# A change to a kernel

A Trainium2 kernel in raw Bass. Each change is traced through the code before it is run; then its result is given, and at the end why.

## The inputs

From the reference program:

~~~python
D_MODEL = 1024
BATCH = 1
SEQ = 256
DEPTH = 2
MIX_WIDTH = D_MODEL
HALF_W = MIX_WIDTH // 2
HEAD_DIM = 64
A_HEADS = HALF_W // (2 * HEAD_DIM)
A_QK_W = A_HEADS * 2 * HEAD_DIM
A_V_W = A_HEADS * 2 * HEAD_DIM
B_HEADS = HALF_W // HEAD_DIM
B_W = B_HEADS * HEAD_DIM
IDX_HEADS = 8
IDX_DIM = 32
DSA_TOPK = 256
C_HEADS = HALF_W // HEAD_DIM
C_W = C_HEADS * HEAD_DIM
MOBA_BLOCK = 256
MOBA_TOPK = 3
S5_GROUP_CH = 16
S5_GROUPS = HALF_W // S5_GROUP_CH
S5_STATE = 64
S5_W = S5_GROUPS * S5_GROUP_CH
ROPE_THETA = 500000.0
ROT_HEAD = HEAD_DIM // 4
ROT_IDX = IDX_DIM // 4
Q_BLOCK = 128
MOBA_QBLOCK = 64
N_GROUPS = 4
EXPERTS_PER_GROUP = 8
N_EXPERTS = N_GROUPS * EXPERTS_PER_GROUP
TOPK_FINE = 2
EXPERT_FF = 512
MOE_BLOCK = 128
NORM_EPS = 1e-6
N_EVEN = (DEPTH + 1) // 2
N_ODD = DEPTH // 2
EVEN_SPLIT = (A_QK_W, A_QK_W, A_V_W, B_W, B_W, B_W, IDX_HEADS * IDX_DIM, IDX_DIM, IDX_HEADS)
EVEN_IN = sum(EVEN_SPLIT)
ODD_SPLIT = (C_W, C_W, C_W, S5_W)
ODD_IN = sum(ODD_SPLIT)
~~~

The reference program's inputs, by name, type and shape:

~~~text
x: float32 [1, 256, 1024]
c: float32 [1, 1024]
ada_w: float32 [2, 1024, 6144]
ada_b: float32 [2, 6144]
moe_wg: float32 [2, 1024, 4]
moe_bg: float32 [2, 4]
moe_we: float32 [2, 1024, 32]
moe_be: float32 [2, 32]
moe_w1: float32 [2, 32, 1024, 512]
moe_w3: float32 [2, 32, 1024, 512]
moe_w2: float32 [2, 32, 512, 1024]
ev_w_in: float32 [1, 1024, 3368]
ev_w_out: float32 [1, 1024, 1024]
a_qn: float32 [1, 64]
a_kn: float32 [1, 64]
a_lq1: float32 [1, 64]
a_lk1: float32 [1, 64]
a_lq2: float32 [1, 64]
a_lk2: float32 [1, 64]
a_subln: float32 [1, 128]
b_qn: float32 [1, 64]
b_kn: float32 [1, 64]
b_idx_kn: float32 [1, 32]
od_w_in: float32 [1, 1024, 2048]
od_w_out: float32 [1, 1024, 1024]
c_qn: float32 [1, 64]
c_kn: float32 [1, 64]
s5_lam_re: float32 [1, 32, 64]
s5_lam_im: float32 [1, 32, 64]
s5_b_re: float32 [1, 32, 64, 16]
s5_b_im: float32 [1, 32, 64, 16]
s5_c_re: float32 [1, 32, 16, 64]
s5_c_im: float32 [1, 32, 16, 64]
s5_d: float32 [1, 32, 16]
s5_log_dt: float32 [1, 32]
s5_glu_w: float32 [1, 512, 512]
s5_glu_b: float32 [1, 512]
~~~

## The kernel

This version passes the check below. Parts that the changes do not touch are left out, as marked.

~~~python
from contextlib import ExitStack
import concourse.bass as bass
from concourse import mybir
F32 = mybir.dt.float32
I32 = mybir.dt.int32
ALU = mybir.AluOpType
ACT = mybir.ActivationFunctionType
AX = mybir.AxisListType.X
P = 128
D = 1024
KD = D // P
TOK = 256
TT = TOK // P
LAYERS = 2
NE, NG, EPG = 32, 4, 8
# ... lines 16 to 20 left out
HD = 64
# ... lines 22 to 31 left out
RING = 6
SLOT = 4096
IN0_ORDER = [6, 3, 4, 0, 1, 5, 2]
IN1_ORDER = [3, 0, 1, 2]
# ... lines 36 to 42 stand in the diff
N_MIX1 = N_MOE[0] + 3 * 32
N_ALL = N_MOE[1] + 3 * 32
def n_of(l, *what):
    return LOADS0.index(what) if l == 0 else N_MIX1 + LOADS1.index(what)
def stream():
    slot, fill, old, last, count = [], [], [], {}, [0] * RING
    for n in range(N_ALL):
        s = n % RING
        count[s] += 1
        slot.append(s)
        fill.append(count[s])
        old.append(last.get(s))
        last[s] = n
    return slot, fill, old
SLOT_OF, FILL_OF, OLD_OF = stream()
# ... lines 58 to 64 stand in the diff
    order = [(0, 0), (0, 1)]
    for e in range(1, NE):
        order += [(e, 0), (e, 1), (e - 1, 2)]
# ... lines 68 to 70 left out
def const_layout():
    at, n = {}, 0
# ... lines 73 to 75 left out
        at[name] = (n, n + w)
# ... lines 77 to 79 left out
def build(nc, a, cst_d, out_d):
    ctx = ExitStack()
    with ctx:
        def sb(name, shape, dt=F32):
            return ctx.enter_context(nc.sbuf_tensor(name, shape, dt))
        def sem(name):
            return ctx.enter_context(nc.semaphore(name))
        ring = sb("ring", [P, RING, SLOT])
        cst = sb("cst", [P, CONST_W])
        xT = sb("xT", [P, KD, TOK])
        hT = sb("hT", [P, KD, TOK])
        htok = sb("htok", [P, TT, D])
        modrow = sb("modrow", [P, 512])
        brow = sb("brow", [48 * LAYERS, P])
        modb = sb("modb", [P, LAYERS, 48])
        modc = sb("modc", [P, LAYERS, 48])
        crep = sb("crep", [P, KD, 32])
# ... lines 97 to 117 stand in the diff
        wt = sb("wt", [P, TT, PADE])
        cnti = sb("cnti", [P, LAYERS], I32)
        WORK = 14336
        work = sb("work", [P, WORK])
        def C(name):
            lo, hi = CONST_AT[name]
            return cst[:, lo:hi]
        ident, ones, tri = C("ident"), C("ones"), C("tri")
        class Carve:
            def __init__(self, at=0):
                self.at = at
            def __call__(self, *dims):
# ... lines 130 to 134 left out
                assert self.at <= WORK, self.at
# ... lines 136 to 139 left out
                return ap
        prow = work[0:1, 0:PROWS]
        c = Carve(TT * EV_IN)
# ... lines 143 to 153 stand in the diff
        at0 = c.at
        sqs = c(16, HD)
        c.at = at0
# ... lines 157 to 160 left out
        relu_sb = [htok[:, u_, :].rearrange("p (a b) -> p a b", a=4) for u_ in range(2)]
        c.at = TT * EV_IN + 16 * TOK
        PT = c(2, 4, P)
        c = Carve()
        z1 = c(TT, OD_QKV)
        uT = c(4, TOK)
        tmp16_1 = c(2, 16, 16)
# ... lines 168 to 180 stand in the diff
        Sd = c(4, GE * CH)
        Sw = c(4, GE * CH)
        SwT = c(2, 2, TOK)
# ... lines 184 to 188 left out
        ph = c(2, 2, TOK)
# ... lines 190 to 214 left out
        A4 = ctx.enter_context(nc.psum_tensor("A4", [P, 4, 512], F32))
        B4, B5, B6, B7 = (ctx.enter_context(nc.psum_tensor(f"B{i}", [P, 512], F32)) for i in (4, 5, 6, 7))
        TRB = [B6, B7]
        OB = [B4, B5]
        slot_full = [sem(f"slot_full{i}") for i in range(RING)]
        slot_used = sem("slot_used")
        in_cst, in_x, in_c, in_par, in_late = sem("in_cst"), sem("in_x"), sem("in_c"), sem("in_par"), sem("in_late")
        in_brow, par_rows, par_ready = sem("in_brow"), sem("param_rows"), sem("params_ready")
        s_dve, s_act, s_pool = sem("dve_chain"), sem("act_chain"), sem("pool_chain")
        x_tr = sem("x_transposed")
        x_ev = sem("output_rows")
        c_exp, c_silu, c_tr, c_ready = sem("c_exp"), sem("c_silu"), sem("c_transposed"), sem("c_ready")
        ada_done = sem("ada_rows_done")
        sq_ready, ssq_done, var_ready, sd_ready, h_ready = (sem(n) for n in ("sq_ready", "ssq_done", "var_ready", "sd_ready", "h_ready"))
        proj_done, z_ready = sem("proj_done"), sem("z_ready")
        ms_ready, sq_root = sem("ms_ready"), sem("sq_root")
        tr_done, tr_ev = sem("tr_done"), sem("tr_evacuated")
        qk_ready = sem("qk_ready")
        idx_s, idx_relu, idx_acc_s = sem("idx_logits"), sem("idx_relu"), sem("idx_accumulated")
        score, score_read, negmax, expd, attn_ready = (sem(n) for n in ("score", "score_read", "negmax", "exp_done", "attn_ready"))
        pv_done, o_ready = sem("pv_done"), sem("o_ready")
        wout_done, x_upd = sem("wout_done"), sem("x_updated")
        lam_s, lam_e = sem("lam_sums"), sem("lam_exps")
        logit_done, route_d, route_e, mask_ready, rank_done = (sem(n) for n in (
            "logit_done", "route_diff", "route_exp", "mask_ready", "rank_done"))
        class MoeSems:
            def __init__(self, tag):
                def own(name):
                    return sem(name + tag)
# ... lines 244 to 258 left out
        more_full = [[sem(f"more_full{l}_{m}") for m in range(3)] for l in range(LAYERS)]
        ranks_down = [sem(f"ranks_lowered{l}") for l in range(LAYERS)]
        cnt_ready = sem("chunks_counted")
        more_over = sem("more_steps_over")
        out_s = sem("out_written")
        p5_tr, p5_dt, p5_arg, p5_sc, p5_bt, p5_lam = (sem(n) for n in ("s5_lam_T", "s5_dt", "s5_arg", "s5_sincos", "s5_bt_in", "s5_turns"))
# ... lines 265 to 270 stand in the diff
        def slot(n):
            return SLOT_OF[n]
        def fills(n):
            return 16 * FILL_OF[n]
        def used_after(n):
            if n < N_MIX1:
                return n + 1
            return N_MOE[0] + sum(what[0] != "tab" for what in LOADS1[:n - N_MIX1 + 1])
# ... lines 279 to 284 left out
        def slot4(n):
            return ring[:, slot(n), :].rearrange("p (k n) -> p k n", k=4)
        L0_UNITS = [(1, b, t) for t in range(TT) for b in range(4)] + [(0, b, t) for t in range(TT) for b in range(4)]
        L1_UNITS = [(2, b, t) for t in range(TT) for b in range(4)]
        N0, N1 = len(L0_UNITS), len(L1_UNITS)
        LAG_PT, LAG_PV = 3, 4
        ADA1_COLS_AT = 1
# ... lines 292 to 298 stand in the diff
            if j == ADA1_COLS_AT:
                ORDER.append("ada1c0")
        ORDER += ["oB0", "oB1", "oA0", "oA1", "h0_0", "h0_1", "h0_2", "h0_3", "ada1r1", "ada1c1", "ada1r2", "ada1c2",
                  "C0", "C1", "C2", "C3"]
        ORDER += [f"p{N0 + j}" for j in range(N1)] + ["oC0", "oC1", "h1_0", "h1_1", "h1_2", "h1_3"]
        U = {name: u for u, name in enumerate(ORDER)}
# ... lines 305 to 307 left out
        def more_chunks(eng, l, body, before=None, after=None):
# ... lines 309 to 320 left out
        def _(sp):
            def slot_free(n):
# ... lines 323 to 325 left out
                for l in range(LAYERS):
                    if 0 <= old - N_MOE[l] < 3 * NE:
                        e, m = MOE_ORDER[old - N_MOE[l]]
# ... lines 329 to 335 stand in the diff
                slot_free(n)
                sp.dma_start(dst, src).then_inc(slot_full[slot(n)], 16)
            def load_mixer(l):
                w_in, w_out = (a["ev_w_in"], a["ev_w_out"]) if l == 0 else (a["od_w_in"], a["od_w_out"])
                for q, what in enumerate(LOADS0 if l == 0 else LOADS1):
                    n = q + (0, N_MIX1)[l]
                    if what[0] == "ada":
                        r, q4 = divmod(what[2], 4)
                        load(n, slot_rows(n), a["ada_w"][what[1], 256 * q4:256 * q4 + 256, 2048 * r:2048 * r + 2048]
                             .rearrange("(k p) n -> p k n", p=P))
                    elif what[0] == "in":
                        ch = (IN0_ORDER, IN1_ORDER)[l][what[1]]
                        w = min(512, EV_IN - 512 * ch) if l == 0 else 512
# ... lines 349 to 356 stand in the diff
                        load(n, slot4(n), w_out[0, 512 * what[1]:512 * what[1] + 512, :].rearrange("(k p) n -> p k n", p=P))
            def load_moe(l):
# ... lines 359 to 364 left out
                def more_loads(gb, i):
                    for j in range(GE):
                        for m, w in enumerate((w1, w3, w2)):
                            sp.wait_ge(more[l].y, gb * GE + (j + 1))
                            src = w[bass.ds(i * GE + (NE * l + j), 1)].rearrange("e p n -> p (e n)")
                            sp.dma_start(ring[:, slot(m), :], src).then_inc(more_full[l][m], 16)
                def ring_empty(c):
                    sp.wait_ge(main.y, NE * (l + 1) + 1)
                def ring_free(c):
                    sp.wait_ge(more[l].y, c * NE + (NE + 1))
                    sp.sem_inc(more_over, 1)
                more_chunks(sp, l, more_loads, before=ring_empty, after=ring_free)
            sp.dma_start(cst[:, :], cst_d).then_inc(in_cst, 16)
            sp.dma_start(htok[:, :, :], a["x"][0].rearrange("(t p) d -> p t d", p=P)).then_inc(in_x, 16)
# ... lines 379 to 382 left out
        def _(pe):
            def full(n):
                pe.wait_ge(slot_full[slot(n)], fills(n))
            units = [0]
            def pass_bank(name):
                u = units[0]
                assert ORDER[u] == name, (ORDER[u], name)
                units[0] += 1
                if u >= 2:
                    pe.wait_ge(tr_ev, u - 1)
                return TRB[u % 2]
            def tr_unit(name, parts, waits=()):
                for s, v in waits:
                    pe.wait_ge(s, v)
                bank = pass_bank(name)
# ... lines 398 to 400 left out
                ins.then_inc(tr_done, 1)
# ... lines 402 to 414 left out
            def ada_rows(l, r):
                bank = pass_bank(f"ada{l}r{r}")
                ada_part(bank, l, r, range(KD))
                pe.nop().then_inc(tr_done, 1)
# ... lines 419 to 434 left out
            def project0(ch, n, done):
                full(n)
                w = min(512, EV_IN - 512 * ch)
                for t in range(TT):
                    if done + t >= 2:
                        pe.wait_ge(z_ready, done + t - 1)
                    bank = OB[t]
# ... lines 442 to 477 left out
            def att_pv(base, j, s, b, t):
                pe.wait_ge(tr_ev, U[f"p{base + j}"] + 1)
# ... lines 480 to 502 left out
            def out_proj(l, cc):
# ... lines 504 to 507 left out
                for b in range(4):
                    for k in range(4):
                        for f in (2 * b, 2 * b + 1):
                            ins = pe.matmul(A4[:, b, TOK * (f % 2):TOK * (f % 2) + TOK],
                                            slot4(n)[:, k, P * f:P * f + P], hT[:, 4 * cc + k, :],
                                            start=(cc == 1 and k == 0 and f % 2 == 0), stop=(cc == 0 and k == 3),
                                            skip_group_check=True)
# ... lines 515 to 524 left out
            def moe(l):
# ... lines 526 to 597 left out
                pe.wait_ge(tr_ev, U[f"h{l}_3"] + 1)
# ... lines 599 to 644 left out
            pe.transpose(B4[:, 0:KD], ctmp[:, :], ident[0:KD, 0:KD]).then_inc(c_tr, 1)
            for t in range(TT):
                for h in range(2):
                    tr_unit(f"x{2 * t + h}", [htok[:, t, 512 * h + P * b:512 * h + P * b + P] for b in range(4)], [(in_x, 16)])
            for b in range(4):
                sum_squares(0, b)
            tr_unit("bias", [brow[:, :]], [(in_brow, 16)])
            parameter_rows()
# ... lines 653 to 658 stand in the diff
                    pe.wait_ge(idx_relu, 2)
                for half in range(2):
                    w = P * (t + 1)
                    for m in range(4):
                        ins = pe.matmul(A4[:, m, TOK * half:TOK * half + w], idxT[32 * m:32 * m + 32, half, P * t:P * t + P],
# ... lines 664 to 666 left out
            for q, ch in enumerate(IN0_ORDER):
# ... lines 668 to 671 left out
                if q == 2:
                    ada_columns(0, 1)
                    for t in range(TT):
                        tr_unit(f"idx{t}", [z0[:, t, 3072:3200], z0[:, t, 3200:3328], ikrep[:, t, :]], [(qk_ready, t + 1)])
                if q == 3:
                    pe.wait_ge(par_ready, 1)
# ... lines 678 to 688 stand in the diff
                            tr_unit(f"B{2 * t + h}", [z0[:, t, 1536 + 512 * h + P * b:1536 + 512 * h + P * b + P] for b in range(4)],
                                    [(qk_ready, 3 + t)])
                    index_logits(1)
            ada_rows(1, 0)
            for t in range(TT):
                for h in range(2):
                    tr_unit(f"A{2 * t + h}", [z0[:, t, 512 * h + P * b:512 * h + P * b + P] for b in range(4)], [(qk_ready, 5 + t)])
            pe.wait_ge(idx_relu, 4)
            pe.wait_ge(z_ready, 14)
            pe.wait_ge(tr_ev, U["A3"] + 1)
# ... lines 699 to 702 left out
            for s, name in ((1, "oB"), (0, "oA")):
                for t in range(TT):
                    tr_unit(f"{name}{t}", [htok[:, t, 512 * s + P * b:512 * s + P * b + P] for b in range(4)],
                            [(o_ready, 3 - 2 * s + t)])
                pe.wait_ge(tr_ev, U[f"{name}1"] + 1)
                out_proj(0, s)
            moe(0)
            for b in range(4):
                sum_squares(2, b)
            pe.wait_ge(h_ready, 6)
            pe.wait_ge(x_upd, 8)
            def s5_input(q4):
# ... lines 715 to 738 stand in the diff
                pe.wait_ge(z_ready, 14 + f)
                for k in range(KD):
                    ins = pe.matmul(B5[:, 0:TOK], slot8(n)[:, k, P * f:P * f + P], hT[:, k, :],
# ... lines 742 to 751 left out
            bank = pass_bank("ada1r1")
# ... lines 753 to 760 left out
            pe.nop().then_inc(tr_done, 1)
# ... lines 762 to 770 left out
            def gate(j):
# ... lines 772 to 785 left out
                pe.wait_ge(tr_ev, U["C3"] + 1)
            pe.wait_ge(tr_ev, U["C1"] + 1)
# ... lines 788 to 792 left out
            pe.wait_ge(tr_ev, U["oC1"] + 1)
            out_proj(1, 0)
            moe(1)
            for h in range(2):
                pe.wait_ge(x_upd, 12 + 2 * (h + 1))
                for t in range(TT):
                    bank = (B4, B5, B6, B7)[2 * h + t]
# ... lines 800 to 803 left out
        def _(dve):
            count = [0]
            def link(ins):
                count[0] += 1
                ins.then_inc(s_dve, 1)
                dve.wait_ge(s_dve, count[0])
            def tt(out, a0, a1, op):
                link(dve.tensor_tensor(out, a0, a1, op))
# ... lines 812 to 815 left out
            def tell(s, n=1):
                dve.nop().then_inc(s, n)
# ... lines 818 to 827 left out
            def add_bias(l, lo, hi, done):
                dve.wait_ge(tr_ev, U[done] + 1)
# ... lines 830 to 852 left out
            def rope(v, t, n, half, cn, sn, tmp):
                cc = C(cn).rearrange("p (t a) -> p t a", t=2)[:, t, :].unsqueeze(1).to_broadcast([P, n, 2 * half])
                ss = C(sn).rearrange("p (t a) -> p t a", t=2)[:, t, :].unsqueeze(1).to_broadcast([P, n, 2 * half])
                ta, tb = tmp[:, 0, 0:n, 0:2 * half], tmp[:, 1, 0:n, 0:2 * half]
# ... lines 857 to 871 left out
            def softmax_unit(base, j, s, b, t, buf, pr):
# ... lines 873 to 877 left out
                src = A4[:, 2 * (u % 2):2 * (u % 2) + 2, 0:w]
# ... lines 879 to 929 left out
            def route(l):
# ... lines 931 to 974 left out
                n_tok, n_more = small[:, 250:251], small[:, 251:252]
                link(dve.tensor_reduce(n_tok, B5[:, 2 * NE:3 * NE], AX, ALU.max))
                ts(n_more, n_tok, CH + 0.5, None, ALU.is_ge)
# ... lines 978 to 983 stand in the diff
                dbase, ebase, mbase = l * NP5 * GROUPS, l * NE, l * TT * GROUPS
                def matrices(sm, col, g, made):
                    io = C("iota").unsqueeze(1).to_broadcast([P, GE, CH])
                    for t in range(TT):
                        r = rankm[:, t, bass.ds(col, GE)].unsqueeze(2).to_broadcast([P, GE, CH])
                        dve.tensor_tensor(Sd[:, g, t, :].rearrange("p (e s) -> p e s", e=GE), io, r, ALU.is_equal).then_inc(sm.mat, 1)
# ... lines 990 to 995 left out
                def copy_dispatched(sm, g, part, before, bank=B4):
                    dve.wait_ge(sm.disp, before + 1)
                    dst = xgT[:, g, 2 * part:2 * part + 2, :] if part < 4 else SwT[:, g, :, :]
                    dve.tensor_copy(dst, bank[:, :].rearrange("p (a b) -> p a b", a=2)).then_inc(sm.disp_ev, 1)
# ... lines 1000 to 1034 left out
                def lower_ranks(c):
                    dve.tensor_scalar(rankm[:, :, :], rankm[:, :, :], float(CH), None, ALU.subtract).then_inc(ranks_down[l], 1)
# ... lines 1037 to 1055 left out
            dve.tensor_copy(crep[:, :, :], B4[:, 0:KD].unsqueeze(2).to_broadcast([P, KD, 32])).then_inc(c_ready, 1)
            dve.wait_ge(tr_ev, U["x3"] + 1)
            for b in range(4):
                square(b)
            dve.wait_ge(tr_ev, U["bias"] + 1)
            up = modb[:, :, :].rearrange("p l (w c) -> p (l w) c", w=2)[:, :, 8:16]
# ... lines 1062 to 1074 stand in the diff
                ik = z0[:, t, 3328:3360]
                tt(sqs[:, 0, 0:32], ik, ik, ALU.mult)
                ms = small[:, 0:1]
                link(dve.tensor_reduce(ms, sqs[:, 0, 0:32], AX, ALU.add))
# ... lines 1079 to 1082 left out
                rope(ik.unsqueeze(1), t, 1, 4, "ic", "is", tmp16)
                link(dve.tensor_copy(ikrep[:, t, :].rearrange("p (r d) -> p r d", r=4), ik.unsqueeze(1).to_broadcast([P, 4, 32])))
                tell(qk_ready)
            dve.wait_ge(lam_e, 1)
            tt(lamt[:, 4:5], lamt[:, 2:3], lamt[:, 3:4], ALU.subtract)
# ... lines 1088 to 1094 stand in the diff
            tt(q(TH), q(LIM), q(DT), ALU.mult)
            tt(q(ARG), q(LRE), q(DT), ALU.mult)
            ts(q(K), q(TH), 1.0 / TWO_PI, None, ALU.mult)
            ts(q(K), q(K), MAGIC, None, ALU.add)
            ts(q(K), q(K), -MAGIC, None, ALU.add)
            stt(q(TURN), q(K), -C1, q(TH), ALU.mult, ALU.add)
            stt(q(TURN), q(K), -C2, q(TURN), ALU.mult, ALU.add)
            ts(q(TURN), q(TURN), 1.0 / TWO_PI, None, ALU.mult)
            ts(q(TC), q(TURN), 0.25, None, ALU.add)
            for x in (TURN, TC):
                y = T1
                ts(q(T1), q(x), MAGIC, None, ALU.add)
                ts(q(T1), q(T1), -MAGIC, None, ALU.add)
                tt(q(x), q(x), q(T1), ALU.subtract)
            tell(p5_arg)
# ... lines 1110 to 1115 stand in the diff
            tt(q(DEN), q(T1), q(T2), ALU.add)
            link(dve.reciprocal(q(DEN), q(DEN)))
            tt(q(T1), q(ABR), q(LRE), ALU.mult)
            tt(q(T2), q(ABI), q(LIM), ALU.mult)
            tt(q(CRE), q(T1), q(T2), ALU.add)
            tt(q(CRE), q(CRE), q(DEN), ALU.mult)
            tt(q(T1), q(ABI), q(LRE), ALU.mult)
            tt(q(T2), q(ABR), q(LIM), ALU.mult)
            tt(q(CIM), q(T1), q(T2), ALU.subtract)
            tt(q(CIM), q(CIM), q(DEN), ALU.mult)
            cre = q(CRE).unsqueeze(2).to_broadcast([P, 16, 16])
            cim = q(CIM).unsqueeze(2).to_broadcast([P, 16, 16])
            tt(Bbar[:, 0], s5b[:, 0], cre, ALU.mult)
            tt(Btmp, s5b[:, 1], cim, ALU.mult)
            tt(Bbar[:, 0], Bbar[:, 0], Btmp, ALU.subtract)
# ... lines 1131 to 1140 stand in the diff
            def set_norm(s, zr, col):
                for t in range(TT):
                    dve.wait_ge(z_ready, zr - 1 + t)
                    norm_rope(z0[:, t, col:col + SETW].rearrange("p (h d) -> p h d", h=16), t, s, sqs, tmp16)
            set_norm(1, 6, 1536)
            for t in range(TT):
                w = P * (t + 1)
                acc = selb[:, t, 0:w]
                for u in range(2 * t, 2 * t + 2):
                    dve.wait_ge(idx_relu, u + 1)
                    for m in range(4):
                        h = 4 * (u % 2) + m
                        prev = C("cb2")[:, 2 * P - w:2 * P] if h == 0 else acc
                        stt(acc, relu_sb[u % 2][:, m, 0:w], z0[:, t, 3360 + h:3361 + h], prev, ALU.mult, ALU.add)
                    tell(idx_acc_s)
                m8 = small[:, 240:248]
                for _ in range(TOPK // 8):
                    link(dve.max(m8, acc))
                    link(dve.match_replace(acc, m8, acc, SENT))
# ... lines 1160 to 1167 stand in the diff
                    softmax_unit(0, j, *units[j], sc_sb, prob)
                if j - 1 >= 8:
                    combine_unit(j - 1, *units[j - 1][1:])
                if j in (3 + LAG_PV, 7 + LAG_PV):
                    out_rows(0, (j - 3 - LAG_PV) // 4, 1, j - LAG_PV + 1, 512)
            out_rows_a(0, 12)
            out_rows_a(1, 16)
            residual(0, 0)
# ... lines 1176 to 1216 stand in the diff
                    s5_rows(q4 - 1)
            def c_norm(t):
# ... lines 1219 to 1222 left out
            dve.wait_ge(y5_read, 4)
# ... lines 1224 to 1226 left out
            dve.tensor_tensor(w0, w0, y5, ALU.mult).then_inc(tanh_in, 1)
# ... lines 1228 to 1230 left out
            dve.tensor_tensor(gy, w0, y5, ALU.mult).then_inc(gy_ready, 1)
# ... lines 1232 to 1235 left out
            dve.tensor_tensor(hT[:, 4:8, :], gy, vv[:, 1], ALU.mult).then_inc(yo_ready, 1)
# ... lines 1237 to 1241 left out
            for h in range(2):
                for t in range(TT):
                    dve.wait_ge(x_tr, 2 * h + t + 1)
                    dve.tensor_copy(htok[:, t, 512 * h:512 * h + 512], (B4, B5, B6, B7)[2 * h + t][:, :]).then_inc(x_ev, 1)
        @block.scalar
        def _(act):
            count = [0]
            def link(ins):
                count[0] += 1
                ins.then_inc(s_act, 1)
                act.wait_ge(s_act, count[0])
# ... lines 1253 to 1260 left out
            def passed(name):
# ... lines 1262 to 1264 left out
                act.wait_ge(tr_done, u + 1)
                return TRB[u % 2]
            def tr_evac(name, dst, nb):
                src = passed(name)[:, 0:P * nb].rearrange("p (a b) -> p a b", a=nb)
                act.copy(dst, src).then_inc(tr_ev, 1)
            def ada_evac(l, what):
                if what[0] == "r":
                    act.copy(modrow[:, :], passed(f"ada{l}{what}")[:, :]).then_inc(tr_ev, 1)
                else:
                    r = int(what[1])
                    act.copy(modc[:, l, 16 * r:16 * r + 16].rearrange("p (g b) -> p g b", g=4),
                             passed(f"ada{l}{what}")[:, :].rearrange("p (b g x) -> p g b x", b=4, g=4)[:, :, :, 0]).then_inc(tr_ev, 1)
# ... lines 1277 to 1282 left out
            def att_exp(base, j, s, b, t, buf, pr):
# ... lines 1284 to 1286 left out
                if j >= 2:
                    act.wait_ge(tr_done, U[f"p{u - 2}"] + 1)
# ... lines 1289 to 1306 left out
            def moe(l):
                for h in range(2):
                    for t in range(TT):
                        src = passed(f"h{l}_{2 * h + t}")[:, :].rearrange("p (q k) -> p q k", k=KD)
                        act.copy(htok[:, t, :].rearrange("p (k q) -> p q k", k=KD)[:, 64 * h:64 * h + 64, :], src).then_inc(tr_ev, 1)
# ... lines 1312 to 1324 left out
                for q in range(NE + 1):
                    if q < NE:
                        silu(main, q, ebase + q)
                    if q:
# ... lines 1329 to 1337 stand in the diff
                            act.wait_ge(tab_out[b], 16 * (k // STAGED))
                        act.activation(piece, ph[:, v], ACT.Sin, scale=SIN_SCALE).then_inc(tab_done, 1)
                        act.wait_ge(tab_done, k + 2)
                        act.dma_start(tab_d[:, v, 2 * TOK * u:2 * TOK * u + 2 * TOK], piece.rearrange("p a b -> p (a b)")).then_inc(tab_out[b], 16)
                def more_experts(gb, i):
                    for j in range(GE):
                        e1 = gb * GE + j
# ... lines 1345 to 1352 left out
            act.copy(modb[:, :, :].rearrange("p l c -> p (l c)"), passed("bias")[:, 0:48 * LAYERS]).then_inc(tr_ev, 1)
# ... lines 1354 to 1356 left out
            def z_evac(q, t):
# ... lines 1358 to 1360 left out
                act.copy(z0[:, t, 512 * ch:512 * ch + w], OB[t][:, 0:w]).then_inc(z_ready, 1)
            def index_relu(u):
                t, half, w = u // 2, u % 2, P * (u // 2 + 1)
# ... lines 1364 to 1366 left out
                act.activation(relu_sb[u % 2][:, :, 0:w], A4[:, :, TOK * half:TOK * half + w], ACT.Relu).then_inc(idx_relu, 1)
            for q in range(7):
                for t in range(TT):
                    z_evac(q, t)
                if q == 0:
                    act.wait_ge(lam_s, 1)
                    act.activation(lamt[:, 2:4], lamt[:, 0:2], ACT.Exp).then_inc(lam_e, 1)
                    root(1, small[:, 0:1])
                    root(2, small[:, 0:1])
                if q == 1:
                    ada_evac(0, "r1")
                    act.copy(s5p[:, 0:2, :], passed("lam")[:, 0:32].rearrange("p (a b) -> p a b", a=2)).then_inc(tr_ev, 1)
                    act.activation(s5p[:, 2, :], logdt[:, :], ACT.Exp).then_inc(p5_dt, 1)
# ... lines 1380 to 1382 left out
                    act.activation(s5p[:, 10, :], s5p[:, 8, :], ACT.Sin, scale=SIN_SCALE).then_inc(p5_sc, 1)
                if q == 2:
                    ada_evac(0, "c1")
                    for t in range(TT):
                        tr_evac(f"idx{t}", idxT[:, 0:3, P * t:P * t + P], 3)
                    root(3, small[:, 0:16])
                    root(4, small[:, 0:16])
                if q == 3:
                    index_relu(0)
# ... lines 1392 to 1401 stand in the diff
                            tr_evac(f"B{2 * t + h}", qkT0[:, 8 + 4 * h:12 + 4 * h, P * t:P * t + P], 4)
                    index_relu(2)
                    index_relu(3)
                if q >= 5:
                    root(q, small[:, 0:16])
# ... lines 1407 to 1423 left out
            for f in range(4):
                act.wait_ge(proj_done, 15 + f)
                act.copy(uT[:, f, :], B5[:, 0:TOK]).then_inc(z_ready, 1)
# ... lines 1427 to 1435 left out
            for t in range(TT):
                if t:
                    act.wait_ge(tanh_in, 1)
                    act.activation(vv[:, 0], vv[:, 0], ACT.Tanh, scale=GELU_C).then_inc(tanh_out, 1)
# ... lines 1440 to 1454 left out
            for h in range(2):
                for t in range(TT):
                    act.wait_ge(x_ev, 2 * h + t + 1)
                    act.dma_start(out_d[0, P * t:P * t + P, 512 * h:512 * h + 512], htok[:, t, 512 * h:512 * h + 512]).then_inc(out_s, 16)
            act.wait_ge(out_s, 64)
        @block.gpsimd
        def _(pool):
            count = [0]
            def link(ins):
                count[0] += 1
                ins.then_inc(s_pool, 1)
                pool.wait_ge(s_pool, count[0])
            at = 0
            for name, w in PARAMS:
                pool.dma_start(prow[:, at:at + w], a[name][0:1, :]).then_inc(in_par, 16)
                at += w
            pool.wait_ge(h_ready, 2)
            for dst, src, slow in S5_PARAMS:
                pool.dma_start(dst, src, allow_slow_non_contiguous=slow).then_inc(in_s5, 16)
            pool.wait_ge(z_ready, 6)
            for dst, src, slow in LATE_PARAMS:
# ... lines 1476 to 1494 stand in the diff
                        chained(pool.tensor_scalar(phr, phr, -MAGIC, None, ALU.add))
                        if v == 0:
                            chained(pool.tensor_tensor(ph[:, v], ph[:, v], phr, ALU.subtract))
                            pool.nop().then_inc(ph_ready, 1)
                        else:
                            pool.tensor_tensor(ph[:, v], ph[:, v], phr, ALU.subtract).then_inc(ph_ready, 1)
                    assert step[0] <= K
# ... lines 1502 to 1521 left out
    for cn, sn, rot in (("rc", "rs", 16), ("ic", "is", 8)):
# ... lines 1523 to 1544 left out
~~~

## The check

Each version is built for the chip and then run in the instruction-level simulator with its race detector on. The run must end, and the outputs must be finite and agree with the reference within bounds. A version can fail by a data race, a semaphore race, a deadlock, NaN or inf, wrong values, a read of memory that it has not written, or a refusal by the build. The simulator fills memory that was never written with NaN and refuses most reads of bytes that still belong to an earlier tile.

## Change 1, to the kernel above

~~~diff
--- before.py
+++ after.py
@@ -36,7 +36,7 @@
 LOADS0 = ([("ada", 0, j) for j in range(4)] + [("in", 0), ("in", 1)] + [("ada", 0, j) for j in range(4, 8)]
           + [("in", 2), ("in", 3)] + [("ada", 0, j) for j in range(8, 12)] + [("in", 4), ("in", 5), ("in", 6)]
           + [("ada", 1, j) for j in range(4)] + [("out", 1), ("out", 0)])
-LOADS1 = ([("in", 0), ("tab", 0), ("tab", 1), ("in", 1)] + [("ada", 1, j) for j in (4, 5)] + [("in", 2)]
+LOADS1 = ([("in", 0), ("tab",), ("in", 1)] + [("ada", 1, j) for j in (4, 5)] + [("in", 2)]
           + [("ada", 1, j) for j in (6, 7)] + [("in", 3)] + [("ada", 1, j) for j in range(8, 12)]
           + [("glu",), ("out", 1), ("out", 0)])
 N_MOE = [len(LOADS0), len(LOADS0) + 3 * 32 + len(LOADS1)]
@@ -58,7 +58,8 @@
 CH = 64
 GE = 4
 GROUPS = NE // GE
-TURNS = NE // (2 * GE)
+TURNS = 2
+STEPS = TOK // 2
 NP5 = 5
 PADE = NE + 2 * GE
 def moe_order():
@@ -97,21 +98,22 @@
         crow = sb("crow", [KD, P])
         ctmp = sb("ctmp", [KD, P])
         PROWS = 6 * HD + 32 + 2 * HD + 4 * HD
-        prm = sb("prm", [P, PROWS])
+        KEPT = 8 * HD + 32
+        prm = sb("prm", [P, KEPT])
         gqk = prm[:, 0:6 * HD].rearrange("p (s m d) -> p s m d", s=3, m=2)
         gidx = prm[:, 6 * HD:6 * HD + 32]
         subln = prm[:, 6 * HD + 32:8 * HD + 32]
-        lrow = prm[:, 8 * HD + 32:12 * HD + 32].rearrange("p (m d) -> p m d", m=4)
         lamt = sb("lamt", [P, 8])
         wge = sb("wge", [P, LAYERS, KD, NG + NE])
         bge = sb("bge", [P, LAYERS, NG + NE])
         s5row = sb("s5row", [32, P])
         logdt = sb("logdt", [P, 16])
-        BT = sb("BT", [P, 2, 4, P])
-        CT = sb("CT", [P, 3, 4, P])
+        BT = sb("BT", [P, 2, 2, 4, P])
+        CT = sb("CT", [P, 2, 4, P])
+        K0 = sb("K0", [P, 4, 32])
         s5d = sb("s5d", [P, 4])
         glub = sb("glub", [P, 4])
-        s5p = sb("s5p", [P, 24, 16])
+        s5p = sb("s5p", [P, 20, 16])
         rstd = sb("rstd", [P, TOK])
         small = sb("small", [P, 256])
         rankm = sb("rankm", [P, TT, PADE])
@@ -143,11 +145,11 @@
         s5b = c(2, 16, 16)
         s5c = c(2, 4, HD)
         Bbar = c(2, 16, 16)
-        Bd = c(2, 16, 32)
-        Cd = c(2, 4, P)
+        Bd = c(4, 16, 32)
         Btmp = c(16, 16)
         c = Carve()
         z0 = c(TT, EV_IN)
+        Cd = z0[:, :, 1024:1536].rearrange("p v (q s) -> p v q s", q=4)
         qkT0 = c(16, TOK)
         idxT = c(4, TOK)
         selb = c(TT, TOK)
@@ -168,13 +170,16 @@
         sqs1 = c(16, HD)
         vv = c(2, 4, TOK)
         gy = c(4, TOK)
-        tab_d = nc.dram_tensor("s5_tables", (P, 2, 16 * TOK), F32, kind="Internal").ap()
-        STAGED = 4
-        mm = htok[:, :, :].rearrange("p t (a b) -> p t a b", b=TOK)
+        tab_d = nc.dram_tensor("s5_tables", (P, 2, 16 * STEPS), F32, kind="Internal").ap()
+        STAGED, PIECES = 4, 8
+        mm = htok[:, :, :].rearrange("p t (h a b) -> p (t h) a b", h=2, b=STEPS)
+        hh = vv.rearrange("p s a b -> p s (a b)").rearrange("p s (v a b) -> p s v a b", v=2, b=STEPS)
+        v5 = gy.rearrange("p a b -> p (a b)").rearrange("p (v a b) -> p v a b", v=2, b=STEPS)
         y5 = c(4, TOK)
         qkT1 = c(8, TOK)
         sc_sb1 = uT.rearrange("p (a b) c -> p a b c", a=2)
         prob1 = c(2, 2, TOK)
+        CaT = prob1.rearrange("p a b c -> p (a b c)").rearrange("p (v q s) -> p v q s", v=2, q=4)
         PT1 = c(2, 4, P)
         c = Carve()
         xgT = c(2, KD, GE * CH)
@@ -265,6 +270,7 @@
         ph_ready, tab_ready, bu_done, bu_read, prod_ready, y5_done, tab_used = (sem(n) for n in (
             "phase_ready", "tab_ready", "bu_done", "bu_read", "prod_ready", "y5_done", "tab_used"))
         tab_out = [sem(f"table_written{b}") for b in range(4)]
+        adv_ready = sem("s5_advanced")
         y5_read, tab_done, in_s5 = sem("y5_read"), sem("tables_written"), sem("in_s5")
         tanh_in, tanh_out, gy_ready, glu_done, sig_ready, yo_ready = (sem(n) for n in (
             "tanh_in", "tanh_out", "gy_ready", "glu_done", "sig_ready", "yo_ready"))
@@ -292,7 +298,7 @@
         GATE_AT = 1
         PROJ1 = [(0, 0), (0, 1), (1, 0), (1, 1), (2, 0), (2, 1)]
         ORDER = ["x0", "x1", "x2", "x3", "bias", "ada0r0", "ada0c0", "ada0r1", "lam", "ada0c1", "idx0", "idx1",
-                 "ada0r2", "bt0", "bt1", "ct0", "ct1", "ada0c2", "B0", "B1", "B2", "B3", "ada1r0", "A0", "A1", "A2", "A3"]
+                 "ada0r2", "bt0", "bt1", "bt2", "bt3", "ct0", "ct1", "k0", "ada0c2", "B0", "B1", "B2", "B3", "ada1r0", "A0", "A1", "A2", "A3"]
         for j in range(N0 + LAG_PT):
             if 0 <= j - LAG_PT < N0:
                 ORDER.append(f"p{j - LAG_PT}")
@@ -329,7 +335,7 @@
                         sp.wait_ge(main.ab if m < 2 else main.y, NE * l + e + 1 + m // 2)
                         return
                 if old >= N_MIX1 and LOADS1[old - N_MIX1][0] == "tab":
-                    sp.wait_ge(prod_ready, 8)
+                    sp.wait_ge(prod_ready, 4)
                     return
                 sp.wait_ge(slot_used, used_after(old))
             def load(n, dst, src):
@@ -349,8 +355,8 @@
                         load(n, slot8(n)[:, :, 0:w], w_in[0, :, 512 * ch:512 * ch + w].rearrange("(k p) n -> p k n", p=P))
                     elif what[0] == "tab":
                         for b in range(STAGED):
-                            sp.wait_ge(tab_out[b], 16 * (16 // STAGED))
-                        load(n, ring[:, slot(n), :], tab_d[:, what[1], :])
+                            sp.wait_ge(tab_out[b], 16 * (PIECES // STAGED))
+                        load(n, ring[:, slot(n), :], tab_d.rearrange("p v n -> p (v n)"))
                     elif what[0] == "glu":
                         load(n, slot8(n)[:, 0:4, :], a["s5_glu_w"][0].rearrange("(k p) n -> p k n", p=P))
                     else:
@@ -653,6 +659,16 @@
             pe.wait_ge(c_ready, 1)
             ada_rows(0, 0)
             ada_columns(0, 0)
+            def direct_term():
+                bank = pass_bank("k0")
+                pe.wait_ge(tr_ev, U["ct1"] + 1)
+                for v in range(2):
+                    for q4 in range(4):
+                        for jj in range(4):
+                            ins = pe.matmul(bank[32 * jj:32 * jj + 32, 32 * q4:32 * q4 + 32], Bd[:, v, 4 * q4 + jj, :],
+                                            CT[:, v, q4, 32 * jj:32 * jj + 32], start=(v == 0 and q4 == 0), stop=(v == 1),
+                                            skip_group_check=True)
+                ins.then_inc(tr_done, 1)
             def index_logits(t):
                 pe.wait_ge(tr_ev, U["idx1"] + 1)
                 if t:
@@ -678,11 +694,12 @@
                     index_logits(0)
                     ada_rows(0, 2)
                 if q == 4:
-                    for v in range(2):
+                    for v in range(4):
                         tr_unit(f"bt{v}", [Bd[:, v, 4 * q4:4 * q4 + 4, :].rearrange("p a b -> p (a b)") for q4 in range(4)],
                                 [(p5_bt, 1)])
                     for v in range(2):
                         tr_unit(f"ct{v}", [Cd[:, v, q4, :] for q4 in range(4)])
+                    direct_term()
                     ada_columns(0, 2)
                     for t in range(TT):
                         for h in range(2):
@@ -715,24 +732,29 @@
                 if q4:
                     pe.wait_ge(bu_read, q4)
                 for v in range(2):
-                    for jj in range(4):
-                        ins = pe.matmul(A4[:, jj, TOK * v:TOK * v + TOK],
-                                        BT[32 * jj:32 * jj + 32, v, q4, :], uT[32 * jj:32 * jj + 32, q4, :],
-                                        start=True, stop=True)
+                    for step in range(2):
+                        for jj in range(4):
+                            ins = pe.matmul(A4[:, jj, STEPS * v:STEPS * v + STEPS], BT[32 * jj:32 * jj + 32, 1 - step, v, q4, :],
+                                            uT[32 * jj:32 * jj + 32, q4, step:TOK:2], start=(step == 0), stop=(step == 1),
+                                            skip_group_check=True)
                 ins.then_inc(bu_done, 1)
             def s5_output(q4):
                 if q4:
                     pe.wait_ge(y5_read, q4)
-                for half in range(2):
-                    src = (mm, vv)[half]
-                    pe.wait_ge(prod_ready, 2 * q4 + half + 1)
-                    for v in range(2):
-                        for jj in range(4):
-                            which = (0, 1)[v] if half == 0 else 2
-                            ins = pe.matmul(B4[32 * jj:32 * jj + 32, 0:TOK], CT[:, which, q4, 32 * jj:32 * jj + 32],
-                                            src[:, v, jj, :], start=(half == 0 and v == 0), stop=(half == 1 and v == 1),
-                                            skip_group_check=True)
-                    ins.then_inc(y5_done, 1)
+                for jj in range(4):
+                    pe.matmul(B4[32 * jj:32 * jj + 32, 0:STEPS], K0[32 * jj:32 * jj + 32, q4, :],
+                              uT[32 * jj:32 * jj + 32, q4, 0:TOK:2], start=True, stop=False, skip_group_check=True)
+                pe.wait_ge(adv_ready, 1)
+                pe.wait_ge(prod_ready, q4 + 1)
+                for v in range(2):
+                    for jj in range(4):
+                        pe.matmul(B4[32 * jj:32 * jj + 32, 1:STEPS], CaT[:, v, q4, 32 * jj:32 * jj + 32],
+                                  hh[:, q4 % 2, v, jj, 0:STEPS - 1], start=False, stop=(v == 1), skip_group_check=True)
+                for v in range(2):
+                    for jj in range(4):
+                        ins = pe.matmul(B4[32 * jj:32 * jj + 32, STEPS:TOK], CT[:, v, q4, 32 * jj:32 * jj + 32],
+                                        hh[:, q4 % 2, v, jj, :], start=(v == 0), stop=(v == 1), skip_group_check=True)
+                ins.then_inc(y5_done, 1)
             n = n_of(1, "in", 0)
             full(n)
             for f in range(4):
@@ -978,6 +1000,18 @@
                 for q in range(2, MORE + 1):
                     stt(n_more, n_tok, q * CH + 0.5, n_more, ALU.is_ge, ALU.add)
                 dve.tensor_copy(cnti[:, l:l + 1], n_more).then_inc(cnt_ready, 1)
+            def advanced_outputs():
+                dve.wait_ge(tr_ev, U["ct1"] + 1)
+                c_re, c_im, a_re, a_im = (x[:, v].rearrange("p q (j c) -> p (q j) c", j=4) for x in (CT, CaT) for v in range(2))
+                are, aim = (s5p[:, n, :].unsqueeze(2).to_broadcast([P, 16, 32]) for n in (18, 12))
+                ta, tb = (mm[:, 2 * h:2 * h + 2].rearrange("p h a b -> p (h a b)")[:, 0:512].rearrange("p (j c) -> p j c", c=32) for h in range(2))
+                dve.tensor_tensor(ta, c_re, are, ALU.mult)
+                tt(tb, c_im, aim, ALU.mult)
+                tt(a_re, ta, tb, ALU.add)
+                dve.tensor_tensor(ta, c_im, are, ALU.mult)
+                tt(tb, c_re, aim, ALU.mult)
+                link(dve.tensor_tensor(a_im, ta, tb, ALU.subtract))
+                tell(adv_ready)
             def moe(l):
                 dve.memset(hid[0:64, :, :], 0.0)
                 route(l)
@@ -1062,13 +1096,14 @@
             ts(up, up, 1.0, None, ALU.add)
             dve.wait_ge(par_rows, 1)
             dve.tensor_copy(prm[:, 0:512], A4[:, 0, :])
-            link(dve.tensor_copy(prm[:, 512:PROWS], A4[:, 1, 0:PROWS - 512]))
+            dve.tensor_copy(prm[:, 512:KEPT], A4[:, 1, 0:KEPT - 512])
+            lp = small[:, 0:256].rearrange("p (a b) -> p a b", a=4)
+            link(dve.tensor_copy(lp, A4[:, 1, KEPT - 512:PROWS - 512].rearrange("p (a b) -> p a b", a=4)))
             tell(par_ready)
+            tt(lp[:, 0:4:2, :], lp[:, 0:4:2, :], lp[:, 1:4:2, :], ALU.mult)
+            link(dve.tensor_reduce(lamt[:, 0:2], lp[:, 0:4:2, :], AX, ALU.add))
+            tell(lam_s)
             norm_modulate(0)
-            lp = small[:, 64:192].rearrange("p (a b) -> p a b", a=2)
-            tt(lp, lrow[:, 0:4:2, :], lrow[:, 1:4:2, :], ALU.mult)
-            link(dve.tensor_reduce(lamt[:, 0:2], lp, AX, ALU.add))
-            tell(lam_s)
             for t in range(TT):
                 dve.wait_ge(z_ready, t + 1)
                 iq = z0[:, t, 3072:3328].rearrange("p (h d) -> p h d", h=8)
@@ -1088,7 +1123,7 @@
             ts(lamt[:, 4:5], lamt[:, 4:5], 0.2, None, ALU.add)
             def q(n):
                 return s5p[:, n, :]
-            LRE, LIM, DT, TH, ARG, MAG, K, TURN, TC, SN, CS, ABR, ABI, DEN, CRE, CIM, T1, T2 = range(18)
+            LRE, LIM, DT, TH, ARG, MAG, K, TURN, TC, SN, CS, ABR, ABI, DEN, CRE, CIM, T1, T2, AR, MAG2 = range(20)
             dve.wait_ge(in_s5, 16 * N_S5)
             dve.wait_ge(tr_ev, U["lam"] + 1)
             dve.wait_ge(p5_dt, 1)
@@ -1110,6 +1145,8 @@
             dve.wait_ge(p5_sc, 1)
             tt(q(ABR), q(MAG), q(CS), ALU.mult)
             tt(q(ABI), q(MAG), q(SN), ALU.mult)
+            tt(q(AR), q(MAG), q(CS), ALU.mult)
+            tt(q(MAG2), q(MAG), q(MAG), ALU.mult)
             ts(q(ABR), q(ABR), -1.0, None, ALU.add)
             tt(q(T1), q(LRE), q(LRE), ALU.mult)
             tt(q(T2), q(LIM), q(LIM), ALU.mult)
@@ -1131,10 +1168,20 @@
             tt(Bbar[:, 1], s5b[:, 1], cre, ALU.mult)
             tt(Btmp, s5b[:, 0], cim, ALU.mult)
             tt(Bbar[:, 1], Bbar[:, 1], Btmp, ALU.add)
+            are = q(AR).unsqueeze(2).to_broadcast([P, 16, 16])
+            aim = q(ABI).unsqueeze(2).to_broadcast([P, 16, 16])
+            aB = s5b
+            tt(aB[:, 0], Bbar[:, 0], are, ALU.mult)
+            tt(Btmp, Bbar[:, 1], aim, ALU.mult)
+            tt(aB[:, 0], aB[:, 0], Btmp, ALU.subtract)
+            tt(aB[:, 1], Bbar[:, 1], are, ALU.mult)
+            tt(Btmp, Bbar[:, 0], aim, ALU.mult)
+            tt(aB[:, 1], aB[:, 1], Btmp, ALU.add)
             link(dve.memset(Bd, 0.0))
             for v in range(2):
                 for gp in range(2):
-                    link(dve.tensor_copy(Bd[64 * gp:64 * gp + 64, v, :, 16 * gp:16 * gp + 16], Bbar[64 * gp:64 * gp + 64, v]))
+                    dve.tensor_copy(Bd[64 * gp:64 * gp + 64, v, :, 16 * gp:16 * gp + 16], Bbar[64 * gp:64 * gp + 64, v])
+                    link(dve.tensor_copy(Bd[64 * gp:64 * gp + 64, 2 + v, :, 16 * gp:16 * gp + 16], aB[64 * gp:64 * gp + 64, v]))
                 for gp in range(2):
                     ts(Cd[:, v, :, 64 * gp:64 * gp + 64], s5c[:, v], C("par")[:, gp:gp + 1], (1.0, -1.0)[v], ALU.mult, ALU.mult)
             tell(p5_bt)
@@ -1160,8 +1207,6 @@
                 ts(acc, acc, SENT, -BIG, ALU.not_equal, ALU.mult)
                 tt(acc, acc, C("cb2")[:, 2 * P - w:2 * P], ALU.add)
             set_norm(0, 10, 0)
-            dve.wait_ge(tr_ev, U["ct1"] + 1)
-            link(dve.tensor_scalar(CT[:, 1], CT[:, 0], -1.0, None, ALU.mult))
             units = L0_UNITS
             for j in range(N0 + 1):
                 if j < N0:
@@ -1176,41 +1221,42 @@
             norm_modulate(1)
             moe(0)
             for b in range(STAGED):
-                dve.wait_ge(tab_out[b], 16 * (16 // STAGED))
+                dve.wait_ge(tab_out[b], 16 * (PIECES // STAGED))
             norm_modulate(2)
             def s5_quad(q4):
                 dve.wait_ge(bu_done, q4 + 1)
-                cs, sn = (ring[:, slot(n_of(1, "tab", v)), 4 * TOK * q4:4 * TOK * q4 + 4 * TOK].rearrange("p (j t) -> p j t", t=TOK)
-                          for v in range(2))
-                bur, bui = A4[:, :, 0:TOK], A4[:, :, TOK:2 * TOK]
-                if q4:
-                    dve.wait_ge(y5_done, 2 * q4 - 1)
+                cs, sn = (ring[:, slot(n_of(1, "tab")), 2048 * v + 4 * STEPS * q4:2048 * v + 4 * STEPS * q4 + 4 * STEPS]
+                          .rearrange("p (j t) -> p j t", t=STEPS) for v in range(2))
+                bur, bui = (A4[:, :, STEPS * v:STEPS * v + STEPS] for v in range(2))
                 dve.tensor_tensor(mm[:, 0], cs, bur, ALU.mult)
-                tt(mm[:, 1], sn, bui, ALU.mult)
-                if q4:
-                    dve.wait_ge(y5_done, 2 * q4)
-                tt(vv[:, 0], mm[:, 0], mm[:, 1], ALU.add)
-                dve.tensor_tensor(mm[:, 0], cs, bui, ALU.mult)
-                dve.tensor_tensor(mm[:, 1], sn, bur, ALU.mult).then_inc(bu_read, 1)
+                dve.tensor_tensor(mm[:, 1], sn, bui, ALU.mult)
+                dve.tensor_tensor(mm[:, 2], cs, bui, ALU.mult)
+                dve.tensor_tensor(mm[:, 3], sn, bur, ALU.mult).then_inc(bu_read, 1)
                 dve.wait_ge(bu_read, q4 + 1)
-                tt(vv[:, 1], mm[:, 0], mm[:, 1], ALU.subtract)
+                dve.tensor_tensor(v5[:, 0], mm[:, 0], mm[:, 1], ALU.add)
+                tt(v5[:, 1], mm[:, 2], mm[:, 3], ALU.subtract)
                 for v in range(2):
                     for jj in range(4):
-                        mg = s5p[:, MAG, 4 * q4 + jj:4 * q4 + jj + 1].to_broadcast([P, TOK])
-                        ins = dve.tensor_tensor_scan(vv[:, v, jj, :], mg, vv[:, v, jj, :], 0.0, ALU.mult, ALU.add)
+                        mg = s5p[:, MAG2, 4 * q4 + jj:4 * q4 + jj + 1].to_broadcast([P, STEPS])
+                        ins = dve.tensor_tensor_scan(v5[:, v, jj, :], mg, v5[:, v, jj, :], 0.0, ALU.mult, ALU.add)
                 link(ins)
-                dve.tensor_tensor(mm[:, 0], cs, vv[:, 0], ALU.mult)
-                dve.tensor_tensor(mm[:, 1], sn, vv[:, 1], ALU.mult).then_inc(prod_ready, 1)
-                dve.wait_ge(prod_ready, 2 * q4 + 1)
-                dve.tensor_tensor(vv[:, 0], sn, vv[:, 0], ALU.mult)
-                dve.tensor_tensor(vv[:, 1], cs, vv[:, 1], ALU.mult).then_inc(prod_ready, 1)
+                dve.tensor_tensor(mm[:, 0], cs, v5[:, 0], ALU.mult)
+                dve.tensor_tensor(mm[:, 1], sn, v5[:, 1], ALU.mult)
+                dve.tensor_tensor(mm[:, 2], sn, v5[:, 0], ALU.mult)
+                tt(mm[:, 3], cs, v5[:, 1], ALU.mult)
+                if q4 > 1:
+                    dve.wait_ge(y5_done, q4 - 1)
+                dve.tensor_tensor(hh[:, q4 % 2, 0], mm[:, 0], mm[:, 1], ALU.subtract)
+                dve.tensor_tensor(hh[:, q4 % 2, 1], mm[:, 2], mm[:, 3], ALU.add).then_inc(prod_ready, 1)
+                dve.wait_ge(prod_ready, q4 + 1)
             def s5_rows(q4):
-                dve.wait_ge(y5_done, 2 * q4 + 2)
-                ins = dve.scalar_tensor_tensor(y5[:, q4, :], uT[:, q4, :], s5d[:, q4:q4 + 1], B4[:, 0:TOK], ALU.mult, ALU.add)
-                ins.then_inc(y5_read, 1)
-            for v in range(2):
-                n = n_of(1, "tab", v)
-                dve.wait_ge(slot_full[slot(n)], fills(n))
+                dve.wait_ge(y5_done, q4 + 1)
+                pairs = [x[:, q4, :].rearrange("p (j s) -> p s j", s=2) for x in (y5, uT)]
+                dve.scalar_tensor_tensor(pairs[0], pairs[1], s5d[:, q4:q4 + 1], B4[:, 0:TOK].rearrange("p (s j) -> p s j", s=2),
+                                         ALU.mult, ALU.add).then_inc(y5_read, 1)
+            advanced_outputs()
+            n = n_of(1, "tab")
+            dve.wait_ge(slot_full[slot(n)], fills(n))
             for q4 in range(4):
                 s5_quad(q4)
                 if q4:
@@ -1329,9 +1375,9 @@
                         copy_y(main, q - 1, ebase + q - 1)
                     if q < NE:
                         copy_hidT(main, q, ebase + q)
-                    if l == 0 and q % 2 == 1:
-                        u, v = q // 4, q // 2 % 2
-                        k, b = q // 2, q // 2 % STAGED
+                    if l == 0 and q % 4 == 1:
+                        k, b = q // 4, q // 4 % STAGED
+                        u, v = k // 2, k % 2
                         piece = hT[:, 2 * b:2 * b + 2, :]
                         act.wait_ge(ph_ready, k + 1)
                         if k >= STAGED:
@@ -1392,10 +1438,11 @@
                     index_relu(1)
                     ada_evac(0, "r2")
                 if q == 4:
+                    for v in range(4):
+                        tr_evac(f"bt{v}", BT[:, v // 2, v % 2], 4)
                     for v in range(2):
-                        tr_evac(f"bt{v}", BT[:, v], 4)
-                    for v in range(2):
-                        tr_evac(f"ct{v}", CT[:, 2 * v], 4)
+                        tr_evac(f"ct{v}", CT[:, v], 4)
+                    tr_evac("k0", K0[:, :, :].rearrange("p a b -> p (a b)").unsqueeze(1), 1)
                     ada_evac(0, "c2")
                     for t in range(TT):
                         for h in range(2):
@@ -1476,19 +1523,19 @@
                 pool.dma_start(dst, src, allow_slow_non_contiguous=slow).then_inc(in_late, 16)
             TURN = 7
             pool.wait_ge(x_upd, 4)
-            time = C("time").unsqueeze(1).to_broadcast([P, 2, TOK])
+            time = C("time")[:, 0:TOK:2].unsqueeze(1).to_broadcast([P, 4, STEPS])
             K = 7
             with pool.Fori(0, TURNS) as i:
                 for u in range(2):
                     pool.wait_ge(tab_done, i * 4 + (2 * u + 1))
-                    turn = s5p[:, TURN, bass.ds(i * 4 + 2 * u, 2)].unsqueeze(2).to_broadcast([P, 2, TOK])
+                    turn = s5p[:, TURN, bass.ds(i * 8 + 4 * u, 4)].unsqueeze(2).to_broadcast([P, 4, STEPS])
                     step = [0]
                     def chained(ins):
                         step[0] += 1
                         ins.then_inc(s_pool, 1)
                         pool.wait_ge(s_pool, i * (2 * K) + (K * u + step[0]))
                         pool.sem_inc(more_over, 1)
-                    chained(pool.tensor_tensor(ph[:, 1], time, turn, ALU.mult))
+                    chained(pool.tensor_tensor(ph[:, 1].rearrange("p a b -> p (a b)").rearrange("p (a b) -> p a b", b=STEPS), time, turn, ALU.mult))
                     chained(pool.tensor_scalar(ph[:, 0], ph[:, 1], 0.25, None, ALU.add))
                     for v in range(2):
                         chained(pool.tensor_scalar(phr, ph[:, v], MAGIC, None, ALU.add))
~~~

### Trace

1. Hunks in order.
- `LOADS1`: one `("tab",)` replaces two.
- `TURNS = 2`, `STEPS` = 128.
- Buffers: `prm` 800→544, `BT` doubled, `CT` 3→2, new `K0`, `s5p` 24→20.
- `Bd` doubled; `Cd` moves into `z0`.
- `tab_d` halved; `mm`, `hh`, `v5`, `CaT` views over `htok`, `vv`, `gy`, `prob1`.
- `adv_ready`; `ORDER` gains bt2, bt3, k0.
- SP waits `prod_ready` 4 and a halved `tab_out`.
- PE: `direct_term`, `s5_input`, `s5_output`.
- DVE: `advanced_outputs`, the lambda block moved, `AR`/`MAG2`, `aB`, `s5_quad`, `s5_rows`.
- ACT: table pieces, evacuations. Pool: four pairs per step.

2. Space. In bytes per partition: ring 98304, work 57344, xT+hT+htok 24576, modrow 2048, brow 512, modb+modc 768, crep 1024, crow+ctmp 1024, prm 2176, lamt 32, wge 2304, bge 288, s5row 512, logdt 64, BT 8192, CT 4096, K0 512, s5d+glub 32, s5p 1280, rstd 1024, small 1024, rankm+wt 640, cnti 8: 207784. The Trainium skill's SBUF page gives about 208 KiB usable, so about 5,000 bytes (about 1,260 floats) remain for `cst`. `CONST_W` is left out. If ident, ones and tri are 128 wide each, the other visible constants (cb2 at least 256, time 256, iota 64, ropes 96, par 2) bring about 1058 floats. Net growth is 1280 bytes. No overflow is shown, but the margin is thin.

3. Do `Bd` and `Cd` lie on live bytes? From TT*EV_IN = 6736: s5b 0–512, s5c –1024, Bbar –1536, Bd –3584, Btmp –3840, the old end, all under `qkT0`. ACT writes `qkT0` with B0..B3 only after `tr_evac("k0", ...)`, which needs the `tr_done` of `direct_term`, the last reader of Bd. `Cd` is z0 columns 1024:1536, chunk 2, last in `IN0_ORDER`, so ACT writes it at q=6, after evacuating ct1 at q=4. `prow` covers only 0:800. Both halves gp=0,1 fill Cd's 128 columns. No clash.

4. `aB = s5b` is written after the last s5b read (`tt(Btmp, s5b[:, 0], cim...)`, linked). bt0,1 go to `BT[:, 0]` (B), bt2,3 to `BT[:, 1]` (aB). `AR` is 18 and `ABI` is 12, as `advanced_outputs` indexes them; index 19 is the last of 20.

5. `direct_term`. Could waiting for ct1's evacuation hang? ACT at q=4 evacuates bt0..bt3, ct0, ct1 needing only their `tr_done`, which PE has issued already. Flags: start occurs at v=0, q4=0 for each jj, one quadrant each. Later q4 find clear bits and overwrite; v=1 adds. That is the PSUM page's rule of `first_mm` clearing bank × quadrant. The evacuation is [P,1,128] on both sides. K0[in, out] = CT0·B0 + CT1·B1, with CT1 = −Im C: Re(CB).

6. Lambda block. A4[:, 1, 0:32] fills prm 512:544; columns 32:288 (256) fill all of `small`. The product and reduction are linked before `small` can be reused. `tell(par_ready)` follows the last linked A4 copy. ACT meets `lam_s` earlier than before.

7. Tables. Pool: i,u give pairs 0,4,8,12, the last slice 12:16. Time is even samples; ph[:, 1] holds four pairs of 128. ACT takes q=1,5,...,29: k=0..7, u=k//2, v=k%2. `ph_ready` reaches 8 from 2·2·2 increments; Pool's `tab_done` targets 1,3,5,7 match one initial increment, implied by `tab_done, k + 2`, plus two per unit. Each `tab_out[b]` gets 2·16=32, what SP and DVE await. Columns 512u+128a match the reader's `4 * STEPS * q4` plus 128·jj; sine starts at 2048. The load is 4096 floats, one slot. `more_over` now gets fewer increments from Pool; its waiters, if any, are not printed.

8. Ring. LOADS1: in0, tab, in1, ada4, ada5, in2, ada6, ada7, in3. ada7 replaces tab and waits `prod_ready` 4; earlier both ada6 and ada7 waited for it. `used_after` skips tab. `prod_ready` 4 follows the linked last read of cs/sn. No new cycle is visible.

9. `s5_input`. Bank jj has row tile jj only. v=0: step 0 starts, step 1 adds; v=1: its start clears bits, not the finished v=0 data. aB meets even inputs, B odd. Next q4 waits `bu_read`, which rides on the fourth product, the last A4 reader. Good.

10. `s5_quad`. Four products, wait `bu_read`, add/subtract into v5, scan with MAG2, products, then hh[q4%2]. q4=2 waits `y5_done` 1 and q4=3 waits 2, which frees the buffer of q4−2. PE awaits `prod_ready` q4+1. For q4=1, s5_output(0) may still read hh[0] while hh[1] is written. DVE's strict FIFO covers unlinked earlier writes followed by a linked one.

11. `s5_output`. Does the K0 matmul reach B4 too early, ahead of the old `prod_ready` wait? For q4=0 PE has passed `h_ready` 6 and `x_upd` 8, after the MoE's B4 readers; later q4 wait `y5_read`. Flags: K0 starts columns 0:128; CaT adds to 1:128 from hh 0:127; the odd half's start clears bits after the even half is done. Column 0 gets no stop, with `skip_group_check=True`. Values: y(2j) = Re(Ca·h(2j−1)) + Re(CB)u(2j), y(2j+1) = Re(C·h). CaT0 = CT0·are + CT1·aim and CaT1 = CT1·are − CT0·aim are right with CT1 = −Im C. `s5_rows` deinterleaves s=0 even, s=1 odd, on y5 and uT alike.

12. K0 uses four row tiles in one bank. The PSUM page quotes a vendor warning about row tiles sharing a bank, yet measures collisions per bank × quadrant; here row tile jj writes only quadrant jj. The following 128-row matmul uses the same rows, and matmuls complete in program order. This is the least settled access.

13. `CaT` over `prob1` (11776–12800): written after moe(0) and the `tab_out` waits; later attention writes are gated behind DVE's softmax, printed after `y5_read` 4, hence after PE's last CaT read. `ta`, `tb` are mm[:, 0] and mm[:, 2], separate. `hh` and `v5` yield to the gating after the same wait.

14. The `TRB` parity shifts by three units; `pass_bank` and `passed` both derive it from ORDER. Unseen direct uses of B6/B7 cannot be judged.

15. Weighing: algebra, counts, overlays and flags agree. The riskiest new access is K0's early start in B4, closed by `pe.wait_ge(x_upd, 8)` and `pe.wait_ge(y5_read, q4)`; remaining doubts are the SBUF total and the row tiles. A pass is the forecast.

Verdict before the run: it passes the check (chance of passing: 80 in 100).

### Result

The version passed the check.

## Why change 1 passed

A near version failed with a data race:

~~~text
PsumBankConflict: PSUM bank conflict (core 0): DVE READ(A4) and the earlier PE WRITE(A4) both use PSUM bank 0, partitions 0-31, and nothing orders them: the earlier instruction is PE instruction #1889 and engine DVE is only synchronized with PE instructions through #1880.
Prior Instruction I-3477 :  PE Matmult out=[dt.float32@A4_set+256:[[2048, 128], [1, 128]]] in=[dt.float32@work_set+3328:[[14336, 32], [2, 128]], dt.float32@BT_set+1152:[[2048, 32], [1, 128]]] start_tensor_calc=True stop_tensor_calc=False tile_size=(32, 128) tile_position=(0, 0) 
[cut]
~~~

From that version to this one (the hunks that bear on the fault; 2 others are left out):

~~~diff
--- before.py
+++ after.py
@@ -730,20 +730,18 @@
             pe.wait_ge(x_upd, 8)
             def s5_input(q4):
-                if q4 > 1:
-                    pe.wait_ge(bu_read, q4 - 1)
+                if q4:
+                    pe.wait_ge(bu_read, q4)
                 for v in range(2):
-                    at = TOK * (q4 % 2) + STEPS * v
                     for step in range(2):
                         for jj in range(4):
-                            ins = pe.matmul(A4[:, jj, at:at + STEPS], BT[32 * jj:32 * jj + 32, 1 - step, v, q4, :],
+                            ins = pe.matmul(A4[:, jj, STEPS * v:STEPS * v + STEPS], BT[32 * jj:32 * jj + 32, 1 - step, v, q4, :],
                                             uT[32 * jj:32 * jj + 32, q4, step:TOK:2], start=(step == 0), stop=(step == 1),
                                             skip_group_check=True)
                 ins.then_inc(bu_done, 1)
             def s5_output(q4):
-                if q4 > 1:
-                    pe.wait_ge(y5_read, q4 - 1)
-                at = TOK * (q4 % 2)
+                if q4:
+                    pe.wait_ge(y5_read, q4)
                 for jj in range(4):
-                    pe.matmul(B4[32 * jj:32 * jj + 32, at:at + STEPS], K0[32 * jj:32 * jj + 32, q4, :],
+                    pe.matmul(B4[32 * jj:32 * jj + 32, 0:STEPS], K0[32 * jj:32 * jj + 32, q4, :],
                               uT[32 * jj:32 * jj + 32, q4, 0:TOK:2], start=True, stop=False, skip_group_check=True)
                 pe.wait_ge(adv_ready, 1)
@@ -1230,6 +1228,5 @@
                 cs, sn = (ring[:, slot(n_of(1, "tab")), 2048 * v + 4 * STEPS * q4:2048 * v + 4 * STEPS * q4 + 4 * STEPS]
                           .rearrange("p (j t) -> p j t", t=STEPS) for v in range(2))
-                at = TOK * (q4 % 2)
-                bur, bui = A4[:, :, at:at + STEPS], A4[:, :, at + STEPS:at + TOK]
+                bur, bui = (A4[:, :, STEPS * v:STEPS * v + STEPS] for v in range(2))
                 dve.tensor_tensor(mm[:, 0], cs, bur, ALU.mult)
                 dve.tensor_tensor(mm[:, 1], sn, bui, ALU.mult)
~~~

The easiest place to break is the reuse of A4 from one `q4` to the next. `s5_input` puts its results for `v` 0 and 1 in columns 0:256 of each bank, where DVE reads `bur` and `bui`. The line that keeps it right is `if q4:` / `pe.wait_ge(bu_read, q4)`. The increment rides on the fourth product, `mm[:, 3]`, the last A4 reader of the trip.

The near version had `if q4 > 1`, so `q4` = 1 did not wait, and used `at = TOK * (q4 % 2) + STEPS * v` to write the other half. The message's writer has output `A4_set+256` and operand `BT_set+1152`, which is 1024 + 128: step 0, `v` 0, `q4` 1, `jj` 0. The message does not name the DVE reader; it is likely one of the `q4` = 0 products, since DVE was ordered only through PE #1880. Columns 0:256 and 256:512 lie in the same 2 KiB bank.

The deciding rule, from the message and the skill's PSUM page, is that conflicts go by bank × quadrant, not by address. B4 had the same split; the passing version waits with `pe.wait_ge(y5_read, q4)`. That B4 would have failed too is not run.

The trace in hindsight. The forecast was right. Step 9 decided it: it took the `bu_read` wait and named its carrier as the last A4 reader; step 11 noted the matching `y5_read` wait for B4, without naming its carrier. Step 15 ranked the B4 start as riskiest, whereas the near run failed on A4.

Step 13 is false where it says the softmax is "printed after `y5_read` 4": only the definition of `softmax_unit` and its layer-0 call are printed; the layer-1 calls are left out. Step 11's "after the MoE's B4 readers" also rests partly on left-out lines.

The build settles step 2's doubt that the space might not fit. Step 12's question about row tiles sharing a bank on the chip is not settled by a simulator pass.

To carry over. When a change reuses or splits a PSUM bank between a TensorE writer and a VectorE reader, check that the writer waits for the last read of that bank and quadrant, since disjoint columns give no protection.
